# A change to a kernel

A Trainium2 kernel in raw Bass. Each change is traced through the code before it is run; then its result is given, and at the end why.

## The inputs

From the reference program:

~~~python
D_MODEL = 1024
BATCH = 1
SEQ = 256
DEPTH = 2
CHUNK = 64
N_MIXERS = 2
N_ATTN_LAYERS = (DEPTH + 1) // 2
N_REC_LAYERS = DEPTH // 2
N_HEADS = 16
HEAD_DIM = D_MODEL // N_HEADS
LEFT_CHUNKS = 8
BAND_CHUNKS = LEFT_CHUNKS + 1
BAND = BAND_CHUNKS * CHUNK
MAX_REL_DIST = 128
N_REL = 2 * MAX_REL_DIST + 1
NEG_INF = -1e30
D_RNN = D_MODEL
N_RG_BLOCKS = 8
RG_BLOCK = D_RNN // N_RG_BLOCKS
CONV_WIDTH = 4
RG_C = 8.0
D_FF = 4 * D_MODEL
RMS_EPS = 1e-6
DEPTH_2 = 1
HEAD_DIM_2 = 64
ATTN_WIDTH = D_MODEL // 2
N_ATTN_HEADS = ATTN_WIDTH // HEAD_DIM_2
N_KV_HEADS = 2
KV_WIDTH = N_KV_HEADS * HEAD_DIM_2
WINDOW = 128
BLOCK = 128
ROPE_THETA = 500000.0
ROTARY_DIM = HEAD_DIM_2 // 4
POOL_WINDOWS = (2, 4, 8, 16)
N_POOL_GROUPS = len(POOL_WINDOWS)
POOL_WIDTH = D_MODEL // 2
POOL_GROUP_WIDTH = POOL_WIDTH // N_POOL_GROUPS
MIX_WIDTH = ATTN_WIDTH + POOL_WIDTH
IN_WIDTH = ATTN_WIDTH + 2 * KV_WIDTH + POOL_WIDTH
D_FF_2 = 2816
EPS = 1e-6
_drawn_inputs = setup_inputs
def setup_inputs(seed=0):
    out = dict(first_inputs(seed))
    for name, value in second_inputs(seed + 1).items():
        if name != "x":
            out[name + "_2"] = value
    return out
def setup_inputs(seed=0):
    import zlib
    import numpy as np
    out = dict(_drawn_inputs(seed))
    spreads = {}
    factors = {'rec_b_ga': 28.226,
     'rec_b_gx': 8.0,
     'rec_b_o': 4.418,
     'sink_logits_2': 30.501,
     'ffn2_norm_2': 3.067}
    for name, (base, spread) in spreads.items():
        noise = np.random.default_rng([zlib.crc32(name.encode()), seed]).standard_normal(out[name].shape)
        drawn = base * np.exp(spread * noise) if base else spread * noise
        out[name] = jnp.asarray(drawn.astype(out[name].dtype))
    for name, factor in factors.items():
        out[name] = (out[name] * factor).astype(out[name].dtype)
    return out
~~~

## The kernel

This version passes the check below. Parts that the changes do not touch are left out, as marked.

~~~python
from contextlib import ExitStack, contextmanager
import numpy as np
import concourse.bass as bass
from concourse import mybir
F32 = mybir.dt.float32
F32R = mybir.dt.float32r
BF16 = mybir.dt.bfloat16
ACT = mybir.ActivationFunctionType
ALU = mybir.AluOpType
P = 128
S = 256
T = S // P
D = 1024
KB = D // P
EPS = 1e-6
HD = 64
QSCALE = HD ** -0.5
# ... lines 18 to 20 left out
HEADS_2, KV_2, WINDOW, ROT, THETA = 8, 2, 128, 16, 500000.0
POOL_WINDOWS = (2, 4, 8, 16)
PG = len(POOL_WINDOWS)
NEG = -1e30
PIECE = 2048
RING = 3
RAW = 6
LOOK = RING - 1
# ... lines 29 to 38 left out
    def of(self, mult=1, plus=0):
# ... lines 40 to 47 left out
class Series:
    def __init__(self, nc, name, unit=1):
        self.sem, self.unit, self.claimed = nc.alloc_semaphore(name), unit, 0
    def claim(self, n):
        self.claimed += n
        return self.claimed - n
# ... lines 54 to 58 left out
    def op(self, engine, emit, after=(), name=None, signal=None):
        if name:
            assert signal is None and self.loop_now is None and name not in self.named, name
            signal = self.done[engine]
            self.named[name] = (signal, Step(signal.claim(1)))
        self.queues[engine].append((emit, list(after), signal))
# ... lines 65 to 76 left out
        for emit, after, signal in entries:
# ... lines 78 to 97 left out
def steps(plan, first, count, per, body, straight=0):
# ... lines 99 to 107 left out
def bcast(ap, *dims):
    return bass.AP(tensor=ap.tensor, offset=ap.offset, ap=[list(ap.ap[0])] + [list(d) for d in dims])
def build(nc, A, out):
# ... lines 111 to 118 left out
    xT_hi, xT_lo = sb("xT_hi", [P, KB, S], F32R), sb("xT_lo", [P, KB, S], F32R)
    z_hi, z_lo = sb("z_hi", [P, 3, 2 * S], F32R), sb("z_lo", [P, 3, 2 * S], F32R)
    rms = sb("rms", [P, S])
    ident, ones = sb("ident", [P, P]), sb("ones", [P, S])
# ... lines 123 to 130 left out
    pool_w = sb("pool_w", [P, PG, P])
# ... lines 132 to 135 left out
    bank = [nc.alloc_psum_tensor(f"bank{i}", [P, 512], F32)[:, :] for i in range(8)]
    acc = [[bank[0], bank[1]], [bank[2], bank[3]]]
    RMS_BANK = bank[7]
    def at(kib, *shape):
        n, o = int(np.prod(shape)), int(kib * 256)
        assert (o + n) * 4 <= work_bytes, (kib, shape)
        v = work[:, o:o + n]
        if len(shape) == 1:
            return v
        names = "abcd"[:len(shape)]
        return v.rearrange(f"p ({' '.join(names)}) -> p {' '.join(names)}", **dict(zip(names, shape)))
    def r32(ap):
        return ap.bitcast(F32)
# ... lines 149 to 151 left out
    def col(name, k):
        return cols[:, col_at[name] + k:col_at[name] + k + 1]
# ... lines 154 to 158 left out
    used = Series(nc, "used")
    z_t = Series(nc, "z_t")
# ... lines 161 to 168 left out
    xlo_done = [Series(nc, "xlo0_done"), Series(nc, "xlo1_done")]
    mix_hi = Series(nc, "mix_hi")
    mix_lo = Series(nc, "mix_lo")
    const_in = {}
    def load(name, dst, src, engine="pool", after=()):
        const_in[name] = Series(nc, f"in_{name}", 16)
        op(engine, lambda e: e.dma_start(dst, src), after=after, signal=const_in[name])
    def has(name):
        return (const_in[name], 0)
# ... lines 178 to 184 left out
    def load_piece(n, src, kind):
        n, slot = as_step(n), as_step(n).slot(RAW)
        dst = raw[slot].rearrange("p (k c) -> p k c", k=KB if kind == "U" else 2)
# ... lines 188 to 191 left out
    def split_hi(n):
        n = as_step(n)
        s, r = n.slot(RING), n.slot(RAW)
        after = [(landed[r], Step(n.c // RAW, n.loop, n.per // RAW))]
        if free(n, RING):
            after.append((used, n.of(1, -RING)))
        op("act", lambda e: e.activation(w_hi[s], raw[r], ACT.Copy), after=after, signal=hi_done)
    def split_lo(n):
        n = as_step(n)
        s, r = n.slot(RING), n.slot(RAW)
        op("dve", lambda e: e.tensor_tensor(w_lo[s], raw[r], r32(w_hi[s]), ALU.subtract),
           after=[(hi_done, n)], signal=lo_done)
    def split_piece(n):
        if as_step(n).loop is not None or as_step(n).c < TOTAL:
            split_hi(n), split_lo(n)
    def split_now(n):
        return [(hi_done, n), (lo_done, n)]
    def u_piece(n, dst, after=(), after_k=None, between=None, freed=None):
        n, s = as_step(n), as_step(n).slot(RING)
        whi = w_hi[s].rearrange("p (k c) -> p k c", k=KB)
        wlo = w_lo[s].rearrange("p (k c) -> p k c", k=KB)
        def block(k):
            def emit(e):
                for b in range(2):
                    o = dst[:, b * S:(b + 1) * S]
                    for i, (w, x) in enumerate(((whi, xT_hi), (whi, xT_lo), (wlo, xT_hi))):
                        last = e.matmul(o, w[:, k, b * P:(b + 1) * P], x[:, k, :],
                                        start=(k == 0 and b == 0 and i == 0), stop=(k == KB - 1 and i == 2),
                                        skip_group_check=True)
                return last
            return emit
        for k in range(KB):
            op("pe", block(k), after=(list(after) + split_now(n) if k == 0 else []) + (after_k(k) if after_k else []),
               signal=used if k == KB - 1 else None, name=f"{freed}{k}" if freed and k < KB - 1 else None)
            if after_k and turn_later:
                turn_later.pop(0)()
            if between and k in between:
                between[k]()
    def d_part(n, lhs, t, kks, halves, first=False, last=False, after=(), signal=None):
# ... lines 231 to 233 left out
        def emit(e):
            for kk in kks:
                xhi, xlo = lhs(kk, t)
                for x, ws in ((xhi, (whi, wlo)), (xlo, (whi,))):
                    for w in ws:
                        for half in halves:
                            mm = e.matmul(acc[t][half], x, w[:, kk, half * 512:(half + 1) * 512],
                                          start=(first and kk == 0 and x is xhi and w is whi),
                                          stop=(last and kk == 1 and x is xlo), skip_group_check=True)
            return mm
        op("pe", emit, after=after, signal=signal)
    def d_piece(n, lhs, first=False, after=()):
# ... lines 246 to 249 left out
    def last_d_pieces(one, two, between=None):
        (n1, lhs1, after1), (n2, lhs2, after2) = one, two
        c = acc_done.claim(2)
        d_part(n1, lhs1, 0, (0, 1), (0, 1), after=list(after1) + split_now(n1))
# ... lines 254 to 290 left out
    norms, turn_later, QS = [], [], 4
    def turn_h(name, gains, acc0=None, scale=1.0, between=None, x_at=4,
# ... lines 293 to 300 left out
        def add(t, q):
# ... lines 302 to 306 left out
        def turn(t, q):
            def emit(e):
                for i in range(2):
                    k = 2 * q + i
                    tr = e.transpose(banks[q][:, i * P:(i + 1) * P], h[:, t, k * P:(k + 1) * P], ident)
                return tr
# ... lines 313 to 321 left out
        def halves(t, q):
            i = base + QS * t + q
            src = full[:, q, :].rearrange("p (k s) -> p k s", k=2)
            hi, lo = (x[:, q * 2:q * 2 + 2, t * P:(t + 1) * P] for x in (xT_hi, xT_lo))
# ... lines 326 to 389 left out
    def spread_rms(name):
        for t in range(T):
            op("pe", lambda e, t=t: e.matmul(RMS_BANK[:, t * P:(t + 1) * P], ones[:, 0:P], diag[:, t, :],
                                             start=True, stop=True),
               after=[f"{name}_diag{t}", "ones", (xlo_done[1], QS * len(norms) - 1)], name=f"{name}_spread{t}")
        op("dve", lambda e: e.tensor_copy(rms, RMS_BANK[:, 0:S]), after=[f"{name}_spread{T - 1}"],
           name=f"{name}_rms")
    def x_block_ready(j):
        return lambda k: [(xlo_done[t], QS * (j - 1) + k // 2) for t in range(T)]
    def rms_pair():
        return bcast(rms, [0, 2], [1, S])
    def pair(ap):
        return ap.rearrange("p (b s) -> p b s", b=2)
    def feed_forward(name, ups, down, width, straight=0):
        pairs, nu = width // (2 * P), len(ups)
        each, n0, bufs = nu + 1, Stream.n, (3 if nu == 1 else 2)
        b_zt, b_zf = z_t.claim(pairs), z_f.claim(pairs)
# ... lines 407 to 417 left out
        def up(p):
# ... lines 419 to 421 left out
            for i in range(nu):
# ... lines 423 to 425 left out
                first = p.loop is None and p.c == 0 and i == 0
# ... lines 427 to 434 left out
        def finish_z(p):
            s, src = p.slot(bufs), psum_of(p, nu - 1)
# ... lines 437 to 462 left out
        for half in range(4):
# ... lines 464 to 480 left out
        ready = last_d_pieces(down_of(last.of(1, -1)), down_of(last))
# ... lines 482 to 490 left out
    def projection(w, order, ready):
        n0 = Stream.n
        Stream.n += len(order)
        for m, i in enumerate(order):
            load_piece(n0 + m, d_src(w, Step(i * 2 * P)), "D")
        return [(Step(n0 + m), lambda kk, t, i=i: (xT_hi[:, 2 * i + kk, t * P:(t + 1) * P],
                                                   xT_lo[:, 2 * i + kk, t * P:(t + 1) * P]), ready(i))
                for m, i in enumerate(order)]
    def project(w, order, ready):
        pieces = projection(w, order, ready)
        for m, (n, lhs, after) in enumerate(pieces[:-2]):
            d_piece(n, lhs, first=(m == 0), after=after)
            split_piece(n.of(1, LOOK))
        return end_projection(pieces)
    def end_projection(pieces, between=None):
        split_piece(pieces[-2][0].of(1, LOOK))
        split_later.append(pieces[-1][0].c + LOOK)
        return last_d_pieces(*pieces[-2:], between=between)
    def projection_beside(turn, piece, first=False):
        n, lhs, after = piece
        def products(steps_):
            steps_[0]()
            d_part(n, lhs, 0, (0, 1), (0, 1), first, after=list(after) + split_now(n))
            steps_[1](), steps_[2]()
            d_part(n, lhs, 1, (0, 1), (0, 1), first, signal=used)
            steps_[3]()
        turn(lambda: split_hi(n.of(1, LOOK)), products, lambda: split_lo(n.of(1, LOOK)))
    def attention(name, pairs, widths, masks, qT, kT, v, o, pt, pp, ready, ready_qk=lambda j: [], sinks=False,
                  bank7_free=(), mix_at=None, bank6_free=[]):
# ... lines 520 to 536 left out
        def scores(j):
            for hd in range(2):
                r = slice(hd * HD, (hd + 1) * HD)
                def emit(e, r=r, hd=hd):
                    for t in range(T):
                        dst = bank[4 + hd][:, off[t]:off[t] + widths[t]]
                        for i, (q_, k_) in enumerate(((q_hi, k_hi), (q_hi, k_lo), (q_lo, k_hi))):
                            mm = e.matmul(dst, q_[r, t * P:(t + 1) * P], k_[r, 0:widths[t]], start=(i == 0),
                                          stop=(i == 2))
                    return mm
# ... lines 547 to 579 left out
        def turn_weights(j, hd):
            def emit(e):
                for i, (t, kt) in enumerate(tiles):
                    a = off[t] + kt * P
                    tr = e.transpose(bank[7][:, i * P:(i + 1) * P], pp[hd][:, a:a + P], ident)
                return tr
# ... lines 586 to 596 left out
        def apply_weights(j):
            def emit(e):
                for hd in range(2):
                    for t in range(T):
                        mine = [(i, kt) for i, (tt, kt) in enumerate(tiles) if tt == t]
                        for m, (i, kt) in enumerate(mine):
                            src = v[:, kt, bass.ds(j.of(P).value(), P)] if j.loop else \
                                v[:, kt, j.c * P:(j.c + 1) * P]
                            mm = e.matmul(bank[6][:, (2 * hd + t) * P:(2 * hd + t + 1) * P],
                                          pt[hd][:, i * P:(i + 1) * P], src, start=(m == 0),
                                          stop=(m == len(mine) - 1))
                return mm
# ... lines 609 to 617 left out
        def store_o(j):
            def emit(e):
                dst = o[:, bass.ds(j.value(), 1), :, :].squeeze(1) if j.loop else o[:, j.c, :, :]
                return e.tensor_tensor(dst.rearrange("p t (h d) -> p h t d", h=2),
                                       bass.AP(tensor=bank[6].tensor, offset=bank[6].offset,
                                               ap=[list(bank[6].ap[0]), [2 * P + HD, 2], [P, 2], [1, HD]]),
                                       bcast(rc, [2, 2], [1, 2], [0, HD]), ALU.mult)
            op("dve", emit, after=[(A_["pv"], j), (A_["rc"], j), (A_["qklo"], j.of(2, 1))], signal=A_["o"])
        if sinks:
            A_["sa"] = Series(nc, f"{name}_sa")
        sink_pair = tiny2
        def side(j):
            if sinks:
                op("pool", lambda e: e.tensor_copy(sink_pair, sink[:, bass.ds(j.of(2).value(), 2)] if j.loop
                                                   else sink[:, 2 * j.c:2 * j.c + 2]),
                   after=prev(A_["sd"], j, 4, -1) + [has("sink")], signal=A_["sx"])
        def beside(j, leave, hi, piece, lo):
            before, j = Step(j - 1), Step(j)
            leave()
            side(j)
            split_qk(j)
            if before.c >= 0:
                recips(before)
                copy_turned(before, 0)
            hi()
            if before.c >= 0:
                copy_turned(before, 1)
            for hd in range(2):
                mask_and_max(j, hd)
                exps(j, hd)
            lo()
            if before.c >= 0:
                piece([lambda: turn_weights(before, 0), lambda: scores(j), lambda: turn_weights(before, 1),
                       lambda: apply_weights(before)])
                store_o(before)
            else:
                piece([lambda: None, lambda: scores(j), lambda: None, lambda: None])
        def last_pair():
            last = Step(pairs - 1)
            recips(last)
            for hd in range(2):
                turn_weights(last, hd)
                copy_turned(last, hd)
            apply_weights(last)
            store_o(last)
        def to_xT(m, dst, after):
            def emit(e):
                for i in range(4):
                    tr = e.transpose(dst[:, i * P:(i + 1) * P], o[:, 2 * m + i // 2, i % 2, :], ident)
                return tr
            op("pe", emit, after=[(A_["o"], 2 * m + 1)] + list(after), name=f"{name}_oT{m}")
            op("act", lambda e: e.activation(xT_hi[:, 2 * m:2 * m + 2, :], pair(dst), ACT.Copy),
               after=[f"{name}_oT{m}"], signal=mix_hi)
            op("dve", lambda e: e.tensor_tensor(xT_lo[:, 2 * m:2 * m + 2, :], pair(dst),
                                                r32(xT_hi[:, 2 * m:2 * m + 2, :]), ALU.subtract),
               after=[(mix_hi, mix_at(m))], signal=mix_lo)
        return beside, last_pair, to_xT, A_
# ... lines 675 to 678 left out
    split_later.append(0)
    turn_h("L0", gain("norm_mix0"), x_at=40, turn_banks=(5, 6, 7, 4))
    split_piece(1)
    ER, FAR = 384, 2 * MAX_REL
    table, er = at(4, FAR + 1), at(5.5, ER)
    load("rel", table[0:N_HEADS, :], A["rel"])
    sp = [at(7 + i / 16, KB) for i in range(6)]
# ... lines 686 to 689 left out
    def small(fn, extra_after=()):
        def queue():
            prior = [chain[-1]] if chain else ["cols"]
            chain.append(f"sp{len(chain)}")
            op("dve", fn, after=prior + list(extra_after), name=chain[-1])
        smalls.append(queue)
# ... lines 696 to 704 left out
    small(lambda e: e.tensor_scalar(sp[3], sp[2], 2.0, None, ALU.add), ["sp_exp"])
# ... lines 706 to 709 left out
    small(lambda e: e.tensor_scalar(sp[5], sp[4], 1.0 / (2 * TERMS + 1), 1.0 / (2 * TERMS - 1), ALU.mult, ALU.add))
    for m in range(TERMS - 2, -1, -1):
        small(lambda e: e.tensor_tensor(sp[5], sp[5], sp[4], ALU.mult))
        small(lambda e, m=m: e.tensor_scalar(sp[5], sp[5], 1.0 / (2 * m + 1), None, ALU.add))
    small(lambda e: e.tensor_tensor(sp[5], sp[5], sp[3], ALU.mult))
    small(lambda e: e.tensor_scalar(sp[0], sp[0], 0.0, None, ALU.max))
    small(lambda e: e.scalar_tensor_tensor(out=sp[5], in0=sp[5], scalar=2.0, in1=sp[0], op0=ALU.mult, op1=ALU.add))
# ... lines 717 to 722 left out
    small(lambda e: e.tensor_tensor(conv_bias, vec("conv_w"), vec("conv_w", 1), ALU.add))
    for tap in range(2, CONV):
        small(lambda e, tap=tap: e.tensor_tensor(conv_bias, conv_bias, vec("conv_w", tap), ALU.add))
    small(lambda e: e.tensor_tensor(conv_bias, conv_bias, vec("b_in"), ALU.mult))
    small(lambda e: e.tensor_tensor(conv_bias, conv_bias, vec("conv_b"), ALU.add))
    w_qkv = A["w_qkv"]
    qT, kT, v = at(24, KB, S), at(32, KB, S), None
    j0 = len(norms)
    acc0 = project(w_qkv[:, 2 * D:3 * D], range(4),
                   lambda i: [(xlo_done[t], QS * (j0 - 1) + i) for t in range(T)])
    close()
    op("dve", lambda e: e.tensor_copy(er[0:N_HEADS, 0:FAR], table[0:N_HEADS, 1:FAR + 1]), after=[has("rel")],
       name="er_near")
    op("dve", lambda e: e.tensor_copy(er[0:N_HEADS, FAR:ER], bcast(table[0:N_HEADS, FAR:FAR + 1], [0, ER - FAR])),
# ... lines 737 to 740 left out
    bias = at(8, N_HEADS, S)
    load("bias", bias, bass.AP(tensor=er_dram.tensor, offset=0, ap=[[1, P], [ER, N_HEADS], [1, S]]),
         after=[(er_out, 0)])
    op("pool", lambda e: e.memset(bias[0:CHUNK, :, 0:CHUNK], NEG), after=[has("bias")], name="bias")
    load("gate_a", gate_w[:, 0], A["w_ga"].rearrange("n c e -> c n e"), engine="pool")
    load("gate_x", gate_w[:, 1], A["w_gx"].rearrange("n c e -> c n e"), engine="pool")
    load("pool_w", pool_w, A["pool_w"].rearrange("n c e -> c n e"), engine="pool")
    load("sink", sink, bass.AP(tensor=A["sink"].tensor, offset=A["sink"].offset, ap=[[0, P], [1, HEADS_2]]),
         engine="pool")
    v = vbuf = sb("v", [P, T, D])
    for t in range(T):
        for half in range(2):
            op("act", lambda e, t=t, half=half: e.activation(v[:, t, half * 512:(half + 1) * 512], acc[t][half],
                                                             ACT.Copy, scale=rstd[:, t:t + 1]),
               after=[acc0[t][half], f"L0_r{t}"], name=f"v{t}{half}")
    split_piece(split_later.pop())
    spread_rms("L0")
    n0, b_zt = Stream.n, z_t.claim(8)
    pp = [at(0, 384), at(1.5, 384)]
    pt = [at(3, 384), at(4.5, 384)]
    seen = [P, S]
    mb = mix_hi.claim(KB // 2)
    assert mix_lo.claim(KB // 2) == mb
    bank6_free = []
    beside, last_pair, to_xT, _ = attention("a1", KB, seen, lambda j, hd, t: bias[:, 2 * j.c + hd, 0:seen[t]][:, ::-1], qT, kT, v,
                             o=qT.rearrange("p j (t c) -> p j t c", t=T), pt=pt, pp=pp,
                             ready=["v11", "bias", "L0_ss1"], ready_qk=lambda j: [(z_t, b_zt + j.c // 2 * 2 + 1)],
                             bank7_free=["L0_rms"], mix_at=lambda m: mb + m, bank6_free=bank6_free)
    def qk_leave(m):
        to = (kT if m % 2 else qT)[:, m // 2 * 2:m // 2 * 2 + 2, :]
        op("dve", lambda e: e.scalar_tensor_tensor(
            out=to, in0=pair(bank[1 + m % 3]), scalar=1.0 if m % 2 else QSCALE, in1=rms_pair(), op0=ALU.mult,
            op1=ALU.mult), after=[(used, n0 + m), "L0_rms"], signal=z_t)
    def qk_piece(m, steps_=None):
        between = dict(zip((1, 3, 4, 6), steps_)) if steps_ else None
        u_piece(n0 + m, bank[1 + m % 3], after=[(z_t, b_zt + m - 3)] if m >= 3 else [["v01", "v10", "v11"][m]],
                between=between)
    for m in range(8):
        load_piece(n0 + m, u_src(w_qkv, Step(m % 2 * D + m // 2 * 2 * P)), "U")
        if m < 2:
# ... lines 781 to 783 left out
            split_piece(n0 + m + LOOK)
            small_steps(4)
        else:
            beside(m - 2, lambda: qk_leave(m - 1), lambda: split_hi(n0 + m + LOOK),
                   lambda between: qk_piece(m, between), lambda: (split_lo(n0 + m + LOOK), small_steps(7)))
    qk_leave(7)
    Stream.n += 8
    assert not smalls
    wo = projection(A["w_o"], range(4), lambda i: [(mix_lo, mb + i), (z_t, b_zt + 7)])
    to_xT(0, bank[0], [])
    to_xT(1, bank[3], [(z_t, b_zt + 5)])
    projection_beside(lambda hi, products, lo: beside(6, lambda: None, hi, products, lo), wo[0], first=True)
    to_xT(2, bank[6], [])
    bank6_free.append((mix_lo, mb + 2))
    projection_beside(lambda hi, products, lo: beside(7, lambda: None, hi, products, lo), wo[1])
    def last_heads():
        last_pair()
        to_xT(3, bank[4], [])
    a0 = end_projection(wo, between=last_heads)
    turn_h("M0", gain("norm_mlp0"), a0)
    a0 = feed_forward("M0", [A["w1"][0]], A["w2"][0], D_FF)
    turn_h("L1", gain("norm_mix1"), a0)
    BP = S + CONV - 1
    xb, xc, rr, nt = at(4, KB, BP), at(13, KB, S), at(21, KB, S), at(29, KB, S)
    ig, sq = [at(37 + i, S) for i in range(2)], [at(39 + i, S) for i in range(2)]
    bo = at(41, D)
    load("b_o", bo, bass.AP(tensor=A["b_o"].tensor, offset=A["b_o"].offset, ap=[[0, P], [1, D]]), after=["L1_h13"])
    op("dve", lambda e: e.tensor_scalar(xb[:, :, 0:CONV - 1],
                                        bcast(cols[:, col_at["b_in"]:col_at["b_in"] + 1], [1, KB], [0, CONV - 1]),
                                        -1.0, None, ALU.mult),
       after=["L1_ss1", (xlo_done[1], QS * len(norms) - 1)], name="conv_pad")
    w_in = A["w_in"]
    n0, b_zt, j1 = Stream.n, z_t.claim(8), len(norms)
    def x_pair(p):
        op("dve", lambda e: e.tensor_tensor(xb[:, 2 * p:2 * p + 2, CONV - 1:], pair(bank[4 + p % 3]), rms_pair(),
                                            ALU.mult), after=[(used, n0 + p), "L1_rms", "L1_ss1"], signal=z_t)
    def conv(p):
        for n in (2 * p, 2 * p + 1):
            op("pool", lambda e, n=n: e.tensor_scalar(xc[:, n, :], xb[:, n, 0:S], col("conv_w", n),
                                                      conv_bias[:, n:n + 1], ALU.mult, ALU.add),
               after=[(z_t, b_zt + p), "conv_pad"], name=f"conv{n}_0")
        for n in (2 * p, 2 * p + 1):
            for tap in range(1, CONV):
                op("dve", lambda e, n=n, tap=tap: e.scalar_tensor_tensor(
                    out=xc[:, n, :], in0=xb[:, n, tap:tap + S], scalar=col("conv_w", tap * KB + n), in1=xc[:, n, :],
                    op0=ALU.mult, op1=ALU.add), after=[f"conv{n}_{tap - 1}"], name=f"conv{n}_{tap}")
    def gates(n):
        dst = bank[n % 4]
        def emit(e):
            e.matmul(dst[:, 0:S], gate_w[:, 0, n, :], xc[:, n, :], start=True, stop=True)
            return e.matmul(dst[:, S:2 * S], gate_w[:, 1, n, :], xc[:, n, :], start=True, stop=True)
        op("pe", emit, after=[f"conv{n}_{CONV - 1}", has("gate_a"), has("gate_x")] +
           ([f"ig{n - 4}"] if n >= 4 else []), name=f"gates{n}")
        op("act", lambda e: e.activation(rr[:, n, :], dst[:, 0:S], ACT.Sigmoid, bias=col("b_ga", n)),
           after=[f"gates{n}", chain[-1]], name=f"r{n}")
        op("act", lambda e: e.activation(ig[n % 2], dst[:, S:2 * S], ACT.Sigmoid, bias=col("b_gx", n)),
           after=[f"bx{n - 2}"] if n >= 2 else [], name=f"ig{n}")
        op("act", lambda e: e.activation(nt[:, n, :], rr[:, n, :], ACT.Tanh, scale=spp[:, n:n + 1]),
# ... lines 842 to 844 left out
    def decays():
        for n in range(KB):
            op("act", lambda e, n=n: e.activation(rr[:, n, :], rr[:, n, :], ACT.Exp, scale=spn[:, n:n + 1]),
# ... lines 848 to 850 left out
            op("dve", lambda e, n=n: e.scalar_tensor_tensor(out=nt[:, n, :], in0=sq[n % 2], scalar=1.0,
                                                            in1=nt[:, n, :], op0=ALU.add, op1=ALU.mult),
# ... lines 853 to 857 left out
    def scans(blocks):
        for n in blocks:
            op("dve" if n < KB // 2 else "pool", lambda e, n=n: e.tensor_tensor(xc[:, n, :], xc[:, n, :],
                                                                                nt[:, n, :], ALU.mult),
               after=[f"mult{n}", f"bx{n}"], name=f"b{n}")
            op("dve", lambda e, n=n: e.tensor_tensor_scan(nt[:, n, :], rr[:, n, :], xc[:, n, :], 0.0, ALU.mult,
                                                          ALU.add), after=[f"b{n}"], name=f"hs{n}")
    def y_pair(p):
        op("dve", lambda e: e.tensor_tensor(xb[:, 2 * p:2 * p + 2, 0:S], pair(bank[[5, 6, 7, 4][p]]), rms_pair(),
                                            ALU.mult),
           after=[(used, n0 + 4 + p)] + [f"conv{n}_{CONV - 1}" for n in range(2 * p, 2 * p + 2)], signal=z_t)
    def mixed(p):
        for n in (2 * p, 2 * p + 1):
            op("act", lambda e, n=n: e.activation(xb[:, n, 0:S], xb[:, n, 0:S], ACT.Gelu_apprx_tanh,
                                                  bias=col("b_in", KB + n)), after=[(z_t, b_zt + 4 + p)],
               name=f"y{n}")
            op("dve", lambda e, n=n: e.tensor_tensor(xc[:, n, :], xb[:, n, 0:S], nt[:, n, :], ALU.mult),
               after=[f"y{n}", f"hs{n}"], name=f"o{n}")
        for n in (2 * p, 2 * p + 1):
            op("act", lambda e, n=n: e.activation(xT_hi[:, n, :], xc[:, n, :], ACT.Copy),
               after=[f"o{n}", f"xT_read{n}" if n < KB - 1 else (used, n0 + 7)], signal=mix_hi)
            op("dve", lambda e, n=n: e.tensor_tensor(xT_lo[:, n, :], xc[:, n, :], r32(xT_hi[:, n, :]), ALU.subtract),
               after=[(mix_hi, mbr + n)], signal=mix_lo)
    mbr = mix_hi.claim(KB)
    assert mix_lo.claim(KB) == mbr
    def rec_piece(m, leave=None, convolve=None, gate=None):
        load_piece(n0 + m, u_src(w_in, Step(m * 2 * P)), "U")
        if m + LOOK < 8:
            split_hi(n0 + m + LOOK)
        if leave:
            leave(m - 1 if m <= 4 else m - 5)
        if m + LOOK < 8:
            split_lo(n0 + m + LOOK)
        if convolve:
            conv(m - 1)
        after = [(z_t, b_zt + m - 3)] if m == 3 else []
        between = {3: lambda: gates(2 * m - 4), 6: lambda: gates(2 * m - 3)} if gate else None
        u_piece(n0 + m, bank[4 + m % 3] if m < 4 else bank[[5, 6, 7, 4][m - 4]], after=after +
                ([(z_t, b_zt + {4: 1, 5: 2, 6: 2, 7: 3}[m])] if m >= 4 else []) +
                (["L1_rms"] if m == 6 else []),
                after_k=x_block_ready(j1) if m == 0 else None, between=between, freed="xT_read" if m == 7 else None)
    rec_piece(0)
    spread_rms("L1")
    rec_piece(1, x_pair, True)
    rec_piece(2, x_pair, True, True)
    rec_piece(3, x_pair, True, True)
    rec_piece(4, x_pair, True, True)
    rec_piece(5, y_pair, False, True)
    decays()
    rec_piece(6, y_pair)
    split_piece(n0 + 8)
    roots()
    scans(range(0, 2))
    rec_piece(7)
    mixed(0)
    scans(range(2, 8))
    split_piece(n0 + 9)
    y_pair(2)
    mixed(1)
    y_pair(3)
    mixed(2), mixed(3)
    for t in range(T):
        op("pool", lambda e, t=t: e.tensor_tensor(h[:, t, :], h[:, t, :], bo, ALU.add),
           after=[has("b_o"), (turned, QS * T * len(norms) - 1), f"L1_ss{t}"], name=f"h_bo{t}")
    Stream.n += 8
    a0 = project(A["rec_w_o"], range(4), lambda i: [(mix_lo, mbr + 2 * i + 1)])
    turn_h("M1", gain("norm_mlp1"), a0, h_ready=["h_bo1"])
    nf = at(8, D)
    load("norm_final", nf, bass.AP(tensor=A["norm_final"].tensor, offset=A["norm_final"].offset,
                                   ap=[[0, P], [1, D]]), after=["M1_h13"])
    a0 = feed_forward("M1", [A["w1"][1]], A["w2"][1], D_FF)
    turn_h("F1", gg, a0, between=nf)
    a0 = feed_forward("F1", [A["f1_gate"], A["f1_up"]], A["f1_down"], D_FF_2)
# ... lines 931 to 937 stand in the diff
    load("mats", mats, A["mats"], after=["X_h13"])
    load("mask2", mask2, A["mask2"], after=["X_h13"])
    load("inv", inv.rearrange("p g w s -> p (g w s)"),
# ... lines 941 to 961 stand in the diff
            a, b = 8 - half + w, 8 + half + w
            op("pool", lambda e, a=a, b=b, w=w: e.tensor_tensor(dd[w], csum[:, b:b + S], csum[:, a:a + S],
                                                                ALU.subtract),
               after=[f"cs{g}_1"] + ([f"pool{g - 1}"] if g else []), name=f"d{g}_{1 + w}")
            op("pool", lambda e, w=w: e.tensor_tensor(dd[w], dd[w], inv[:, g, w, :], ALU.mult),
               after=[has("inv"), f"d{g}_{1 + w}"], name=f"e{g}_{w}")
        op("pool", lambda e: e.tensor_tensor(dd[0], dd[0], dd[1], ALU.add), after=[f"e{g}_0", f"e{g}_1"],
# ... lines 969 to 1051 stand in the diff
    a0 = feed_forward("F2", [A["f2_gate"], A["f2_up"]], A["f2_down"], D_FF_2, straight=2)
    assert Stream.n == TOTAL, (Stream.n, TOTAL)
    close()
    junk, res = at(12, D), at(16, T, D)
    out_done = Series(nc, "out_done", 16)
    for t in range(T):
        for half in range(2):
            hh = h[:, t, half * 512:(half + 1) * 512]
            op("dve", lambda e, hh=hh, a=acc[t][half]: e.scalar_tensor_tensor(
                out=hh, in0=a, scalar=0.5, in1=hh, op0=ALU.mult, op1=ALU.add), after=[a0[t][half]],
               name=f"last_h{t}{half}")
        op("act", lambda e, t=t: e.activation(junk, h[:, t, :], ACT.Square, accum_out=ssq[:, t:t + 1]),
           after=[f"last_h{t}0", f"last_h{t}1"] + ([f"last_ss{t - 1}"] if t else []), name=f"last_ss{t}")
        make_rstd(f"last_r{t}", t, f"last_ss{t}")
    for t in range(T):
        op("dve", lambda e, t=t: e.scalar_tensor_tensor(out=res[:, t, :], in0=h[:, t, :], scalar=rstd[:, t:t + 1],
                                                        in1=nf, op0=ALU.mult, op1=ALU.mult),
           after=[f"last_r{t}", has("norm_last")], name=f"last{t}")
        op("sp", lambda e, t=t: e.dma_start(out[t * P:(t + 1) * P, :], res[:, t, :]), after=[f"last{t}"],
           signal=out_done)
    op("sp", lambda e: e.nop(), after=[(out_done, T - 1), (er_out, 0)])
    with nc.Block() as block:
        @block.sync
        def _(e):
            plan.write("sp", e)
        @block.scalar
        def _(e):
            plan.write("act", e)
        @block.vector
        def _(e):
            plan.write("dve", e)
        @block.gpsimd
        def _(e):
            plan.write("pool", e)
        @block.tensor
        def _(e):
            plan.write("pe", e)
def shape_constants():
    f = np.float32
    freq = f(THETA) ** (-np.arange(0, ROT, 2, dtype=f) / f(ROT))
    ang = np.arange(S, dtype=f)[:, None] * freq[None, :]
    ang = np.concatenate([ang, ang], axis=-1).T
    rope = np.zeros((P, 2, S), f)
    rope[:, 0] = 1.0
    rot = np.zeros((HD, HD), f)
    for d in range(ROT // 2):
        rot[d + ROT // 2, d] = -1.0
        rot[d, d + ROT // 2] = 1.0
    for head in range(P // HD):
        rope[head * HD:head * HD + ROT, 0] = np.cos(ang)
        rope[head * HD:head * HD + ROT, 1] = np.sin(ang)
    mats = np.zeros((P, 5, P), f)
    for a in range(2):
        s = slice(a * HD, (a + 1) * HD)
        mats[s, 0, s] = rot
        for g in range(KV_2):
            mats[g * HD:(g + 1) * HD, 1 + 2 * g, s] = np.eye(HD, dtype=f)
            mats[g * HD:(g + 1) * HD, 2 + 2 * g, s] = rot
    qpos = np.arange(T)[None, :, None] * P + np.arange(P)[:, None, None]
    kpos = np.arange(S)[None, None, :]
    mask = np.where(np.abs(qpos - kpos) <= WINDOW, 0.0, NEG).astype(f)
    t = np.arange(S)
    inv = np.zeros((PG, 2, S), f)
    for g, w in enumerate(POOL_WINDOWS):
        for i in range(2):
            lo, hi = np.clip(t - w // 2 + i, 0, S), np.clip(t + w // 2 + i, 0, S)
            inv[g, i] = 0.5 / (hi - lo)
    return {"rope": rope, "mats": mats, "mask2": mask, "inv": inv}
def kernel(**inputs):
# ... lines 1121 to 1125 left out
    vectors = {"norm_mix0": nm[0], "norm_mix1": nm[1], "norm_mlp0": nl[0], "norm_mlp1": nl[1],
# ... lines 1127 to 1130 left out
               "pool_scale": inputs["pool_scale_2"]}
    arrays = {
        "x": flat("x", S, D), "vectors": np.concatenate([np.asarray(vectors[n]).reshape(-1, P) for n, _ in VECTORS]),
# ... lines 1134 to 1139 left out
        "sink": flat("sink_logits_2", HEADS_2), "pool_w": flat("pool_w_2", PG, P, P),
        "w_out": flat("w_out_2", D, D), "f2_gate": flat("ffn2_w_gate_2", D, D_FF_2),
# ... lines 1142 to 1146 left out
    A = {k: nc.dram_tensor(f"in_{k}", a.shape, F32, kind="ExternalInput").ap() for k, a in arrays.items()}
    out = nc.dram_tensor("out", (1, S, D), F32, kind="ExternalOutput").ap()
    build(nc, A, out[0])
    r = run_bass_kernel_spmd(nc, [{f"in_{k}": a for k, a in arrays.items()}], core_ids=[0])
    return r.results[0]["out"]
~~~

## The check

Each version is built for the chip and then run in the instruction-level simulator with its race detector on. The run must end, and the outputs must be finite and agree with the reference within bounds. A version can fail by a data race, a semaphore race, a deadlock, NaN or inf, wrong values, a read of memory that it has not written, or a refusal by the build. The simulator fills memory that was never written with NaN and refuses most reads of bytes that still belong to an earlier tile.

## Change 1, to the kernel above

~~~diff
--- before.py
+++ after.py
@@ -931,7 +931,7 @@
     turn_h("X", gain("mix_norm"), a0, scale=0.5)
     q2, k2, v2 = at(24, 4, S), at(28, 4, S), vbuf.rearrange("p t (a b) -> p t a b", a=2)[:, :, 0, :]
     cs_t, mats, mask2 = at(18, 2, S), at(20, 5, P), at(32, T, S)
-    pc, csum, dd = at(4, PG, S), at(8, 9 * 32 + 3)[:, 0:S + 17], [at(10 + i, S) for i in range(2)]
+    pc, csums, dd = at(4, PG, S), [at(8, S + 17), at(22.5, S + 17)], [at(10 + i, S) for i in range(2)]
     inv, kv = at(36, PG, 2, S), at(12, 2 * S)
     qf, tq = at(14, 2 * S), at(16, 2 * S)
     load("tables", cs_t, A["rope"], after=["X_h13"])
@@ -941,21 +941,24 @@
          bass.AP(tensor=A["inv"].tensor, offset=A["inv"].offset, ap=[[0, P], [1, PG * 2 * S]]), after=["X_h13"])
     w2_in = A["w_in2"]
     j2, n0, b_zt = len(norms), Stream.n, z_t.claim(5)
-    first_col = [768, 1024, 512, 0, 256]
-    def mix_piece(m):
+    first_col = [512, 0, 768, 256, 1024]
+    def mix_load(m):
         load_piece(n0 + m, u_src(w2_in, Step(first_col[m])), "U")
-        u_piece(n0 + m, bank[4 + m % 3], after=[(z_t, b_zt + m - 3)] if m >= 3 else [],
-                after_k=x_block_ready(j2) if m == 0 else None)
-        split_piece(n0 + m + LOOK)
+    def mix_piece(m, between=None):
+        u_piece(n0 + m, bank[1 + m % 3], after=[(z_t, b_zt + m - 3)] if m >= 3 else [],
+                after_k=x_block_ready(j2) if m == 0 else None, between=between)
     def leave(m, dst, scale=1.0, after=()):
-        op("dve", lambda e: e.scalar_tensor_tensor(out=dst, in0=pair(bank[4 + m % 3]), scalar=scale, in1=rms_pair(),
+        op("dve", lambda e: e.scalar_tensor_tensor(out=dst, in0=pair(bank[1 + m % 3]), scalar=scale, in1=rms_pair(),
                                                    op0=ALU.mult, op1=ALU.mult),
            after=[(used, n0 + m), "X_rms", "X_ss1"] + list(after), signal=z_t)
-    op("pool", lambda e: e.memset(csum[:, 0:9], 0.0), after=["X_ss1", (xlo_done[1], QS * len(norms) - 1)], name="csum0")
+    for i in range(2):
+        op("pool", lambda e, i=i: e.memset(csums[i][:, 0:9], 0.0),
+           after=["X_ss1", (xlo_done[1], QS * len(norms) - 1)], name=f"csum_zero{i}")
     def pool_group(g):
-        half = POOL_WINDOWS[g] // 2
+        half, csum = POOL_WINDOWS[g] // 2, csums[g % 2]
         op("dve", lambda e: e.tensor_tensor_scan(csum[:, 9:9 + S], ones, pc[:, g, :], 0.0, ALU.mult, ALU.add),
-           after=[(z_t, b_zt + g // 2), "csum0"] + ([f"d{g - 1}_2"] if g else []), name=f"cs{g}_0")
+           after=[(z_t, b_zt + 2 + g // 2 * 2), f"csum_zero{g % 2}"] + ([f"d{g - 2}_2"] if g >= 2 else []),
+           name=f"cs{g}_0")
         op("dve", lambda e: e.tensor_copy(csum[:, 9 + S:17 + S], bcast(csum[:, 8 + S:9 + S], [0, 8])),
            after=[f"cs{g}_0"], name=f"cs{g}_1")
         for w in range(2):
@@ -969,83 +972,109 @@
            name=f"mean{g}")
         op("pool", lambda e: e.tensor_tensor(pc[:, g, :], dd[0], pc[:, g, :], ALU.subtract), after=[f"mean{g}"],
            name=f"pool{g}")
-    def pool_product(g):
-        op("pe", lambda e: e.matmul(bank[2 + g // 2][:, (g % 2) * S:(g % 2 + 1) * S], pool_w[:, g, :], pc[:, g, :],
-                                    start=True, stop=True), after=[f"pool{g}", has("pool_w")], name=f"pool_y{g}")
     cos, sin = cs_t[:, 0, :], cs_t[:, 1, :]
     def two(ap):
         return bcast(ap, [0, 2], [1, S])
-    mix_piece(0)
-    spread_rms("X")
-    mix_piece(1)
-    leave(0, pc[:, 0:2, :])
-    pool_group(0), pool_group(1)
-    mix_piece(2)
-    leave(1, pc[:, 2:4, :])
-    pool_group(2), pool_group(3)
-    mix_piece(3)
-    leave(2, pair(kv))
-    pool_product(0), pool_product(1)
-    for g in range(KV_2):
-        def emit(e, g=g):
-            e.matmul(bank[g][:, 0:S], mats[:, 1 + 2 * g, :], kv[:, 0:S], start=True, stop=True)
-            return e.matmul(bank[g][:, S:2 * S], mats[:, 2 + 2 * g, :], kv[:, 0:S], start=True, stop=True)
-        op("pe", emit, after=[(z_t, b_zt + 2), has("mats")], name=f"k_rot{g}")
-    for t in range(T):
-        op("pe", lambda e, t=t: e.transpose(bank[7][:, t * P:(t + 1) * P], kv[:, S + t * P:S + (t + 1) * P], ident),
-           after=["X_rms"], name=f"v_turn{t}")
-    for t in range(T):
+    def turn_kv():
         for g in range(KV_2):
-            op("act", lambda e, t=t, g=g: e.activation(
-                v2[:, t, g * 4 * HD:(g + 1) * 4 * HD].rearrange("p (r d) -> p r d", d=HD),
-                bcast(bank[7][:, t * P + g * HD:t * P + (g + 1) * HD], [0, 4], [1, HD]), ACT.Copy),
-               after=["v_turn1"], name=f"v2_{t}{g}")
-    for g in range(KV_2):
-        op("dve", lambda e, g=g: e.tensor_tensor(tq[:, 0:S], bank[g][:, 0:S], cos, ALU.mult),
-           after=[f"k_rot{g}", has("tables")] + ([f"k2_{g - 1}"] if g else []), name=f"kc{g}")
-        op("dve", lambda e, g=g: e.tensor_tensor(tq[:, S:2 * S], bank[g][:, S:2 * S], sin, ALU.mult), name=f"ks{g}")
-        op("dve", lambda e, g=g: e.tensor_tensor(k2[:, 2 * g:2 * g + 2, :], two(tq[:, 0:S]), two(tq[:, S:2 * S]),
-                                                 ALU.add), after=[f"kc{g}", f"ks{g}"], name=f"k2_{g}")
-    def rope_q(m):
-        i = m - 3
-        leave(m, pair(qf), scale=QSCALE, after=["k2_1"] if i == 0 else ["q2_0", "qsin0"])
-        op("pe", lambda e: e.matmul(bank[i], mats[:, 0, :], qf, start=True, stop=True),
-           after=[(z_t, b_zt + m), "k2_1"], name=f"q_rot{i}")
+            def emit(e, g=g):
+                e.matmul(bank[4 + g][:, 0:S], mats[:, 1 + 2 * g, :], kv[:, 0:S], start=True, stop=True)
+                return e.matmul(bank[4 + g][:, S:2 * S], mats[:, 2 + 2 * g, :], kv[:, 0:S], start=True, stop=True)
+            op("pe", emit, after=[(z_t, b_zt), has("mats")], name=f"k_rot{g}")
+        for t in range(T):
+            op("pe", lambda e, t=t: e.transpose(bank[7][:, t * P:(t + 1) * P], kv[:, S + t * P:S + (t + 1) * P],
+                                                ident), after=["X_rms"], name=f"v_turn{t}")
+    def rope_k():
+        for t in range(T):
+            for g in range(KV_2):
+                op("act", lambda e, t=t, g=g: e.activation(
+                    v2[:, t, g * 4 * HD:(g + 1) * 4 * HD].rearrange("p (r d) -> p r d", d=HD),
+                    bcast(bank[7][:, t * P + g * HD:t * P + (g + 1) * HD], [0, 4], [1, HD]), ACT.Copy),
+                   after=["v_turn1"], name=f"v2_{t}{g}")
+        for g in range(KV_2):
+            op("dve", lambda e, g=g: e.tensor_tensor(tq[:, 0:S], bank[4 + g][:, 0:S], cos, ALU.mult),
+               after=[f"k_rot{g}", has("tables")] + ([f"k2_{g - 1}"] if g else []), name=f"kc{g}")
+            op("dve", lambda e, g=g: e.tensor_tensor(tq[:, S:2 * S], bank[4 + g][:, S:2 * S], sin, ALU.mult),
+               name=f"ks{g}")
+            op("dve", lambda e, g=g: e.tensor_tensor(k2[:, 2 * g:2 * g + 2, :], two(tq[:, 0:S]), two(tq[:, S:2 * S]),
+                                                     ALU.add), after=[f"kc{g}", f"ks{g}"], name=f"k2_{g}")
+    def q_rot(i):
+        op("pe", lambda e: e.matmul(bank[0], mats[:, 0, :], qf, start=True, stop=True),
+           after=[(z_t, b_zt + 1 + 2 * i), "k2_1"] + (["qsin0"] if i else []), name=f"q_rot{i}")
+    def rope_q(i):
         op("dve", lambda e: e.tensor_tensor(q2[:, 2 * i:2 * i + 2, :], pair(qf), two(cos), ALU.mult),
-           after=[(z_t, b_zt + m)], name=f"qcos{i}")
-        op("dve", lambda e: e.tensor_tensor(pair(tq), pair(bank[i]), two(sin), ALU.mult), after=[f"q_rot{i}"],
+           after=[(z_t, b_zt + 1 + 2 * i)], name=f"qcos{i}")
+        op("dve", lambda e: e.tensor_tensor(pair(tq), pair(bank[0]), two(sin), ALU.mult), after=[f"q_rot{i}"],
            name=f"qsin{i}")
         op("dve", lambda e: e.tensor_tensor(q2[:, 2 * i:2 * i + 2, :], q2[:, 2 * i:2 * i + 2, :], pair(tq), ALU.add),
            after=[f"qcos{i}", f"qsin{i}"], name=f"q2_{i}")
-    mix_piece(4)
-    pool_product(2), pool_product(3)
-    rope_q(3)
-    rope_q(4)
-    mp = mix_hi.claim(PG)
-    assert mix_lo.claim(PG) == mp
-    for g in range(PG):
-        src = bank[2 + g // 2][:, (g % 2) * S:(g % 2 + 1) * S]
-        op("act", lambda e, g=g, src=src: e.activation(xT_hi[:, 4 + g, :], src, ACT.Copy, scale=col("pool_scale", g)),
-           after=[f"pool_y{g | 1}", (used, n0 + 4)], signal=mix_hi)
-        op("dve", lambda e, g=g, src=src: e.scalar_tensor_tensor(
-            out=xT_lo[:, 4 + g, :], in0=src, scalar=col("pool_scale", g), in1=r32(xT_hi[:, 4 + g, :]), op0=ALU.mult,
-            op1=ALU.subtract), after=[(mix_hi, mp + (g | 1))], signal=mix_lo)
+    mp = mix_hi.claim(PG + 2)
+    assert mix_lo.claim(PG + 2) == mp
+    mix_order = ["pool0", "pool1", "heads0", "pool2", "pool3", "heads1"]
+    def pool_mix(p, dst, after):
+        for g in (2 * p, 2 * p + 1):
+            op("pe", lambda e, g=g: e.matmul(dst[:, (g % 2) * S:(g % 2 + 1) * S], pool_w[:, g, :], pc[:, g, :],
+                                             start=True, stop=True),
+               after=[f"pool{g}", has("pool_w")] + list(after), name=f"pool_y{g}")
+        for g in (2 * p, 2 * p + 1):
+            src, i = dst[:, (g % 2) * S:(g % 2 + 1) * S], mp + mix_order.index(f"pool{g}")
+            op("act", lambda e, g=g, src=src: e.activation(xT_hi[:, 4 + g, :], src, ACT.Copy,
+                                                           scale=col("pool_scale", g)),
+               after=[f"pool_y{2 * p + 1}", (used, n0 + 4)], signal=mix_hi)
+        for g in (2 * p, 2 * p + 1):
+            src, i = dst[:, (g % 2) * S:(g % 2 + 1) * S], mp + mix_order.index(f"pool{2 * p + 1}")
+            op("dve", lambda e, g=g, src=src: e.scalar_tensor_tensor(
+                out=xT_lo[:, 4 + g, :], in0=src, scalar=col("pool_scale", g), in1=r32(xT_hi[:, 4 + g, :]),
+                op0=ALU.mult, op1=ALU.subtract), after=[(mix_hi, i)], signal=mix_lo)
+    pp2 = [at(0, 2 * S), at(2, 2 * S)]
+    pt2 = [at(34, 2 * S), at(44, 2 * S)]
+    bank6_free_2 = []
+    beside, last_pair, to_xT, _ = attention(
+        "a2", HEADS_2 // 2, [S, S], lambda j, hd, t: mask2[:, t, :], q2, k2, v2,
+        o=q2.rearrange("p j (t c) -> p j t c", t=T), pt=pt2, pp=pp2, ready=["v2_11", has("mask2"), "X_ss1"],
+        ready_qk=lambda j: [f"q2_{j.c // 2}", "k2_1"], sinks=True, bank7_free=["v2_11"],
+        mix_at=lambda m: mp + mix_order.index(f"heads{m}"), bank6_free=bank6_free_2)
+    def nothing():
+        pass
+    mix_load(0)
+    mix_piece(0)
+    split_piece(n0 + LOOK)
+    spread_rms("X")
+    mix_load(1)
+    leave(0, pair(kv))
+    mix_piece(1, {4: turn_kv})
+    rope_k()
+    split_piece(n0 + 1 + LOOK)
+    mix_load(2)
+    leave(1, pair(qf), scale=QSCALE)
+    mix_piece(2, {3: lambda: q_rot(0)})
+    rope_q(0)
+    split_piece(n0 + 2 + LOOK)
+    mix_load(3)
+    beside(0, lambda: leave(2, pc[:, 0:2, :]), lambda: split_hi(n0 + 3 + LOOK),
+           lambda st: mix_piece(3, {4: st[1]}), lambda: split_lo(n0 + 3 + LOOK))
+    pool_group(0), pool_group(1)
+    mix_load(4)
+    beside(1, lambda: leave(3, pair(qf), scale=QSCALE, after=["q2_0", "qsin0"]), lambda: split_hi(n0 + 4 + LOOK),
+           lambda st: mix_piece(4, dict(zip((0, 3, 4, 6), st[:3] + [lambda: (q_rot(1), st[3]())]))),
+           lambda: (rope_q(1), split_lo(n0 + 4 + LOOK)))
     Stream.n += 5
-    pp2 = [at(36, 2 * S), at(38, 2 * S)]
-    pt2 = [at(40, 2 * S), at(42, 2 * S)]
-    ma = mix_hi.claim(2)
-    assert mix_lo.claim(2) == ma
-    beside, last_pair, to_xT, _ = attention("a2", HEADS_2 // 2, [S, S], lambda j, hd, t: mask2[:, t, :], q2, k2, v2,
-                   o=q2.rearrange("p j (t c) -> p j t c", t=T), pt=pt2, pp=pp2,
-                   ready=["q2_1", "v2_11", has("mask2"), "pool3"], ready_qk=lambda j: ["q2_1", "v2_11"],
-                   sinks=True, bank7_free=["v2_11"], mix_at=lambda m: ma + m)
-    for j in range(4):
-        beside(j, lambda: None, lambda: None, lambda st: [f() for f in st], lambda: None)
-    last_pair()
-    to_xT(0, bank[4], [])
-    to_xT(1, bank[5], [])
-    a0 = project(A["w_out"], [2, 3, 0, 1],
-                 lambda i: [(mix_lo, mp + 2 * (i - 2) + 1)] if i >= 2 else [(mix_lo, ma + i)])
+    waits = {i: [(mix_lo, mp + mix_order.index(n)), (z_t, b_zt + 4)]
+             for i, n in enumerate(["heads0", "heads1", "pool1", "pool3"])}
+    wo = projection(A["w_out"], [2, 0, 3, 1], waits.get)
+    pool_mix(0, bank[0], ["qsin1"])
+    projection_beside(lambda hi, products, lo: beside(2, lambda: leave(4, pc[:, 2:4, :]), hi, products, lo), wo[0],
+                      first=True)
+    pool_group(2), pool_group(3)
+    to_xT(0, bank[6], [])
+    bank6_free_2.append((mix_lo, mp + mix_order.index("heads0")))
+    projection_beside(lambda hi, products, lo: beside(3, nothing, hi, products, lo), wo[1])
+    bank6_free_2.append((mix_lo, mp + mix_order.index("pool3")))
+    def last_heads_2():
+        pool_mix(1, bank[5], [])
+        last_pair()
+        to_xT(1, bank[4], [])
+    a0 = end_projection(wo, between=last_heads_2)
     turn_h("F2", gain("ffn2_norm"), a0)
     load("norm_last", nf, bass.AP(tensor=A["norm_last"].tensor, offset=A["norm_last"].offset,
                                   ap=[[0, P], [1, D]]), after=["F2_h13"])
~~~

### Trace

1. Hunks in order.
 - Hunk 1: `csum` becomes `csums`, at 8 and 22.5 KiB of the work buffer.
 - Hunk 2: `first_col` is reordered to kv, q0, pool0/1, q1, pool2/3. Pieces move from banks 4-6 to banks 1-3 (`bank[1 + m % 3]`). `mix_load` is split off. Two memsets replace one. `pool_group` waits on `z_t` at `b_zt + 2 + g // 2 * 2`.
 - Hunk 3: `turn_kv` (banks 4, 5, 7), `rope_k`, `q_rot`/`rope_q` (bank 0), `pool_mix`, and one six-entry claim `mp` on `mix_hi`/`mix_lo`. `pp2` moves to 0 and 2 KiB, `pt2` to 34 and 44 KiB. Attention is interleaved with the pieces and with `wo`, whose order is [2, 0, 3, 1]. `bank6_free_2` and `last_heads_2` are new.

2. Space. `csums[i]` holds 273 floats, 1092 bytes. The second spans 22.5 to about 23.57 KiB, between `mats` (20 to 22.5) and `q2` (24). `pp2` covers 0-4, `pc` 4-8, `csums[0]` 8-9.07, `dd` 10-12, `kv` 12-14, `qf` 14-16, `tq` 16-18, `cs_t` 18-20, `k2` 28-32, `mask2` 32-34, `pt2[0]` 34-36, `inv` 36-44, `pt2[1]` 44-46. Nothing overlaps. The size of `work` is left out, though `bo = at(41, D)` already reaches 45 KiB.

3. Does piece 0 overwrite bank 1 while the residual add of "X" still reads `acc[0][1]`? Block k=0 waits on `xlo_done` for t=0 and t=1, quarter 0. The index `base + QS * t + q` runs t-major, so all transposes of t=0 precede those of t=1. Those transposes read `h`, which the adds write. Bank 1 is therefore read out before `xlo_done[1]` rises. By k=6 every quarter of both t is waited for, which frees banks 2 and 3 for pieces 1 and 2. The left-out add lines are taken only as far as the transposes need their output.

4. Piece reuse. Piece 3 returns to bank 1 after `(z_t, b_zt)`, and piece 4 to bank 2 after `b_zt + 1`. The leaves are queued on DVE in the order 0 to 4, so the five `z_t` indices match. Columns 512 (kv), 0 and 256 (q), 768 and 1024 (pool) match the destinations. `pool_group` waits on +2 for groups 0, 1 and on +4 for groups 2, 3, which are the leaves writing `pc[:, 0:2]` and `pc[:, 2:4]`.

5. csum reuse. Group 2 writes `csums[0]` after `d0_2`, its last reader in group 0; group 3 likewise after `d1_2`. Both zero prefixes are written under `csum_zero0` and `csum_zero1` before any scan needs them.

6. k and q rotation. `k_rot` waits on `(z_t, b_zt)` for kv. `v_turn` waits on `X_rms`, so the RMS copy has left bank 7. `q_rot(0)` waits on `b_zt + 1` and `k2_1`. `leave(3)` rewrites `qf` only after `q2_0` and `qsin0`, so both readers of the old `qf` are done. `q_rot(1)` waits on `b_zt + 3` and `qsin0` before reusing bank 0. `scores(0)` reuses banks 4 and 5; `ready_qk` carries `k2_1`, which follows `kc` and `ks`.

7. Can the interleaving at `beside(1)` lock? On PE, piece 4 issues turn_weights(0,0) after k=0, scores(1) after k=3, turn_weights(0,1) after k=4, then `q_rot(1)` and apply_weights(0) after k=6. On DVE, `leave(3)` comes first, the masks follow, and `rope_q(1)` comes after them. `q_rot(1)` needs `leave(3)`, which needs piece 3 and earlier work, `q2_0` and `qsin0` among it. No cycle shows here.

8. First projection piece. `pool_mix(0, bank[0], ["qsin1"])` is queued before `wo[0]`. It gives `mix_lo` indices mp+0 and mp+1. `wo[0]` has i=2, and `waits[2]` is `(mix_lo, mp + 1)` with `(z_t, b_zt + 4)`. `leave(4)` stands at the head of `beside(2)` on DVE and needs only `used` of piece 4. Both waits are met.

9. Second piece. `to_xT(0, bank[6], [])` is queued before `beside(3)` and gives mp+2. `wo[1]` has i=0 and waits on mp+2 (`heads0`), which is met. The bank 6 list gains that entry before apply_weights(2) is queued.

10. Third piece. `wo[2]` has i=3, and `waits[3]` pairs with "pool3": index 4, so `(mix_lo, mp + 4)`. Who makes that increment? Only the DVE ops in `pool_mix(1, bank[5], [])`, for mp+3 and mp+4. That call stands inside `last_heads_2`, which is passed as `between` to `end_projection(wo, between=last_heads_2)`. `end_projection` does a split, an append, and then calls `last_d_pieces(*pieces[-2:], between=between)`.

11. Inside `last_d_pieces`, the printed lines after the signature unpack, claim two `acc_done`, and then queue `d_part(n1, lhs1, 0, (0, 1), (0, 1), after=list(after1) + split_now(n1))`. No call of `between` stands before that line, so wherever the left-out rest calls it, it comes later. `d_part` ends in `op("pe", emit, after=after, ...)`, and `op` appends to `self.queues[engine]` at once. PE's stream thus holds the wait for mp+4 ahead of `pool_y2` and `pool_y3`, which are also `op("pe", ...)`.

12. Could another increment meet the wait? By then `mix_lo` has received mp+0, mp+1 and mp+2. `heads1` also comes from `last_heads_2`. The lo ops of pool2/pool3 wait on `mix_hi`, whose ACT ops wait on `pool_y3`. So PE waits on DVE, DVE on ACT, and ACT on a PE instruction behind the waiting one. The Trainium skill describes each engine as having its own instruction stream and program counter, with matmuls starting in program order; the LDWEIGHTS pull-ahead does not bring a later matmul past a blocked one. The first attention call differs: there `wo[2]` waits on `mb + 2`, and `to_xT(2, bank[6], [])` is queued before `end_projection`.

13. Remaining places. `pool_mix(1, bank[5], [])` names no reader of bank 5, while mask_and_max(3, 1) or exps(3, 1) read scores there. That could be a race, but `pool_y2` is never issued. The later `bank6_free_2` entry for pool3 belongs to apply_weights(3), also behind the stuck instruction.

14. Weighing. The cycle of steps 10 to 12 holds on every schedule, because it lies in the queue order of PE itself. The bank 5 question lies past that point. Earlier accesses closed on printed waits, apart from the left-out lines named. The forecast is that the run stops with PE waiting for `mix_lo` at the third output-projection piece.

Verdict before the run: it deadlocks (chance of passing: 3 in 100).

### Result

The version deadlocked.

~~~text
DeadlockException: Deadlock detected!
simulate(): machine quiescent with 19 timeline(s) still parked — deadlock:
  core 0 I-1268: parked on SemWait { wait: SyncWait { sync_type: semaphore, id: 104, ant_name: Some("pe_done"), wait_mode: sem_ge_imm, wait_value: Some(44), wait_reg: None }, receive_overhead_ns: 8 }
  core 0 I-2755: parked on SemWait { wait: SyncWait { sync_type: semaphore, id: 125, ant_name: Some("mix_hi"), wait_mode: sem_ge_imm, wait_value: Some(17), wait_reg: None }, receive_overhead_ns: 7 }
  core 0 I-3260: parked on SemWait { wait: SyncWait { sync_type: semaphore, id: 122, ant_name: Some("xhi_done"), wait_mode: sem_ge_imm, wait_value: Some(49), wait_reg: None }, receive_overhead_ns: 35 }
[cut]
~~~

## Trying a fix

Steps 10 to 12 found it. The parked wait for `mix_hi` at 17 is index `mp + 4`, with `mp` 12 after the claims of 4 and 8, which is the wait of pool2/pool3's lo ops; `pool_mix(1, ...)` must precede `end_projection` on PE, in a bank with a named release.

~~~diff
--- before.py
+++ after.py
@@ -1030,5 +1030,5 @@
     pt2 = [at(34, 2 * S), at(44, 2 * S)]
     bank6_free_2 = []
-    beside, last_pair, to_xT, _ = attention(
+    beside, last_pair, to_xT, heads_2 = attention(
         "a2", HEADS_2 // 2, [S, S], lambda j, hd, t: mask2[:, t, :], q2, k2, v2,
         o=q2.rearrange("p j (t c) -> p j t c", t=T), pt=pt2, pp=pp2, ready=["v2_11", has("mask2"), "X_ss1"],
@@ -1070,7 +1070,7 @@
     bank6_free_2.append((mix_lo, mp + mix_order.index("heads0")))
     projection_beside(lambda hi, products, lo: beside(3, nothing, hi, products, lo), wo[1])
+    pool_mix(1, bank[6], [(heads_2["o"], 2)])
     bank6_free_2.append((mix_lo, mp + mix_order.index("pool3")))
     def last_heads_2():
-        pool_mix(1, bank[5], [])
         last_pair()
         to_xT(1, bank[4], [])
~~~

The pool products now precede `wo[2]` on PE, and their inputs come from queues that need nothing behind it. Bank 6 is written only after `store_o(2)`, and the existing `bank6_free_2` entry should hold back apply_weights(3) until `mix_lo` at `mp + 4`. The order of the `mix_hi` and `mix_lo` indices is unchanged. The risk is a second fault in last_heads_2 or a left-out wait that the deadlock hid. Chance of passing: 86 in 100.

The patched version passed the check.

The pass confirms that queuing `pool_mix(1, ...)` ahead of `end_projection` clears the deadlock: a cure in the simulator (the patched version was not run on a chip). It gives up running these products inside `last_heads_2`, and they now wait for `store_o(2)`. That `bank6_free_2` holds back `apply_weights(3)` rests on left-out lines. Bank 5 might serve at the same place with a wait on its score readers; those readers are in left-out lines. Neither the bank nor its wait was tested alone.

## Why change 1 failed

An engine held at a wait cannot reach a later instruction of its own queue, so any instruction of that engine on which the wait depends, directly or through other engines, has to stand earlier in the queue. This comes from `op`, which appends at once, and from the Trainium skill's page on TensorE, where matmuls start in program order. Before the change `pool_product(2), pool_product(3)` were queued ahead of `project(A["w_out"], ...)`. A chip would hang too (not run).

The trace in hindsight. Steps 10 to 12 decided it and hold; the patched version bears them out.

Step 3 rested on left-out add and transpose lines for its order, and step 13 on left-out score readers. Step 7 also leaned on the left-out lines of `mask_and_max` and `copy_turned` without naming them, so step 14 says too much where it has the earlier accesses close on printed waits apart from the left-out lines named. The failing run could not test step 13's doubt about bank 5, since `pool_y2` never issues there. The patched version does not settle it either: it moves these products to bank 6, whose reader for pair 2, `store_o(2)`, is printed and signals `"o"` at index 2. The `bank6_free_2` entry for "pool3", which step 13 took for a matter of apply_weights(3), fits that bank.

To carry over. When work is moved into a callback that a helper calls between its own products, check that no wait the helper queues before the callback needs, directly or through the queues of other engines, an instruction that the callback places behind that wait on the same engine.
